# A change to a kernel

A Trainium2 kernel in Tile. Each change is traced through the code before it is run; then its result is given, and at the end why.

## The inputs

From the reference program:

~~~python
D_MODEL = 1024
BATCH = 1
SEQ = 128
DEPTH = 2
DEC_BATCH = 1
DEC_SEQ = 512
PAST_LEN = 128
GRID_W = 64
ROPE_THETA = 10000.0
Q_BLOCK = 128
EPS = 1e-6
MLA_HEADS = 8
MLA_NOPE = 64
MLA_ROPE = 32
MLA_V = 64
MLA_Q_LORA = 384
MLA_KV_LORA = 256
MLA_WIDTH = MLA_HEADS * MLA_V
MLA_SCALE = (MLA_NOPE + MLA_ROPE) ** -0.5
SWA_HEADS = 8
SWA_KV_HEADS = 2
SWA_DH = 64
SWA_WIDTH = SWA_HEADS * SWA_DH
WINDOW = 128
SWA_SCALE = SWA_DH ** -0.5
GDN_HEADS = 4
GDN_DK = 128
GDN_DV = 128
GDN_WIDTH = GDN_HEADS * GDN_DV
CONV_K = 3
GDN_CHUNK = 64
ATT_HEADS = 4
ATT_KV_HEADS = 2
ATT_DH = 128
ATT_WIDTH = ATT_HEADS * ATT_DH
ATT_SCALE = ATT_DH ** -0.5
L0_SPLIT = (MLA_Q_LORA, MLA_KV_LORA, MLA_ROPE, MLA_WIDTH, SWA_WIDTH, SWA_KV_HEADS * SWA_DH, SWA_KV_HEADS * SWA_DH, SWA_WIDTH)
L1_SPLIT = (GDN_HEADS * (2 * GDN_DK + GDN_DV), 2 * GDN_HEADS, 2 * GDN_HEADS, GDN_WIDTH, ATT_WIDTH, ATT_KV_HEADS * ATT_DH, ATT_KV_HEADS * ATT_DH, ATT_WIDTH)
L0_COLS = sum(L0_SPLIT)
NEG = -1e30
~~~

The reference program's inputs, by name, type and shape:

~~~text
x_prompt: float32 [1, 128, 1024]
x_sample: float32 [1, 512, 1024]
cache_l0_mla_ckv: float32 [1, 128, 256]
cache_l0_mla_krope: float32 [1, 128, 32]
cache_l0_swa_k: float32 [1, 128, 2, 64]
cache_l0_swa_v: float32 [1, 128, 2, 64]
state_l1_gdn: float32 [1, 2, 4, 128, 128]
cache_l1_attn_k: float32 [1, 128, 2, 128]
cache_l1_attn_v: float32 [1, 128, 2, 128]
c: float32 [1, 1024]
c_ctx: float32 [1024]
w_mod0: float32 [1024, 3072]
b_mod0: float32 [3072]
ln0: float32 [1024]
w_in0: float32 [1024, 2464]
mla_q_norm: float32 [384]
w_uq: float32 [384, 768]
mla_kv_norm: float32 [256]
w_ukv: float32 [256, 1024]
swa_sink: float32 [8]
w_out0: float32 [1024, 1024]
w_mod1: float32 [1024, 3072]
b_mod1: float32 [3072]
ln1: float32 [1024]
w_in1: float32 [1024, 3600]
gdn_conv: float32 [3, 1536]
gdn_a_log: float32 [2, 4]
gdn_dt_bias: float32 [2, 4]
gdn_norm: float32 [128]
att_q_norm: float32 [128]
att_k_norm: float32 [128]
w_out1: float32 [1024, 1024]
ln_f: float32 [1024]
~~~

## The kernel

This version passes the check below. Parts that the changes do not touch are left out, as marked.

~~~python
import math
from contextlib import ExitStack
import numpy as np
import concourse.bass as bass
import concourse.tile as tile
from concourse import mybir
from concourse._compat import with_exitstack
from concourse.masks import make_identity
F32 = mybir.dt.float32
F32R = mybir.dt.float32r
AF = mybir.ActivationFunctionType
ALU = mybir.AluOpType
# ... lines 13 to 17 left out
NTOK = 640
NT = 5
EPS = 1e-6
NEG = -1e30
MLA_SCALE = 96 ** -0.5
SWA_SCALE = 64 ** -0.5
ATT_SCALE = 128 ** -0.5
# ... lines 25 to 32 left out
class Kern:
    def __init__(self, ctx, tc, io):
        self.ctx, self.tc, self.nc, self.io = ctx, tc, tc.nc, io
        self.n = 0
        self.dve_share = 2
    def pool(self, name, bufs=1, space=None, ctx=None, side=None):
        kw = {} if space is None else {"space": space}
        if space is not DRAM:
            kw["reuse_waits"] = "tile"
        if side is not None:
            kw["side"] = side
        return (ctx or self.ctx).enter_context(self.tc.tile_pool(name=name, bufs=bufs, **kw))
    def t(self, pool, shape, tag, dt=F32, bufs=None):
        self.n += 1
        kw = {} if bufs is None else {"bufs": bufs}
        return pool.tile(list(shape), dt, tag=tag, name=f"{tag}_{self.n}", **kw)
    def setup(self):
# ... lines 50 to 52 left out
        self.dram = self.pool("dram", space=DRAM)
# ... lines 54 to 58 left out
    def banks(self, ctx, **roles):
        self.n += 1
        self.ps = self.pool(f"ps_{self.n}", space=PSUM, ctx=ctx)
        self.roles = roles
        for r in roles:
            self.acc2() if r == "S2" else self.acc1(r)
    def acc2(self):
        return self.t(self.ps, [128, 2, 512], "S2", bufs=self.roles["S2"])
    def acc1(self, role="tr"):
        if role not in self.roles:
            self.nb = getattr(self, "nb", 0) + 1
            role = ("sc", "tr", "sc", "tr", "sc", "o")[self.nb % 6]
        return self.t(self.ps, [128, 512], role, bufs=self.roles[role])
    def ranked(self, rank):
        def deco(f):
            def g(*a):
                with self.tc.high_priority(rank):
                    return f(*a)
            return g
        return deco
    def blk(self, role="tr"):
        return self.acc1(role).rearrange("p (a b) -> p a b", b=128)
    def load(self, out, src, eng=None):
        return (eng or self.nc.sync).dma_start(out=out, in_=src)
# ... lines 83 to 89 stand in the diff
        nc.tensor.matmul(out, ah, bh, start=start, stop=False)
        nc.tensor.matmul(out, ah, bl, start=False, stop=False)
        nc.tensor.matmul(out, al, bh, start=False, stop=stop)
    def transpose(self, out, in_):
        p = in_.shape[0]
        self.nc.tensor.transpose(out, in_, self.ident[:p, :p])
    def rstd(self, out, ssq, n):
        nc = self.nc
        w = out.shape[1]
        nc.gpsimd.tensor_scalar(out=out, in0=ssq, scalar1=1.0 / n, scalar2=EPS, op0=ALU.mult, op1=ALU.add)
        nc.gpsimd.tensor_tensor(out=out, in0=out, in1=self.nhalf[:, :w], op=ALU.pow)
    def sumsq(self, out, src, junk):
        self.nc.scalar.activation(out=junk, in_=src, func=AF.Square, accum_out=out)
    def unit(self, src, shape, whl=None):
        raw = self.t(self.wraw, [128] + shape, "wraw")
        self.load(raw, src)
        if isinstance(whl, tuple):
            hi, lo = whl
        else:
            hi = self.t(whl or self.whl, [128] + shape, "whi", F32R)
            lo = self.t(whl or self.whl, [128] + shape, "wlo", F32R)
        self.nu = getattr(self, "nu", 0) + 1
        self.split(raw, hi, lo, self.nc.gpsimd if self.nu % 3 == 0 else self.nc.vector)
        return hi, lo
    def unit_in(self, src, raw, hi, lo, eng):
        a, b = src.shape[1:]
        raw, hi, lo = (v[:, 0:a * b].rearrange("p (a b) -> p a b", b=b) for v in (raw, hi, lo))
        self.load(raw, src)
        self.split(raw, hi, lo, eng)
        return hi, lo
    def proj_tok(self, name, n, hT, use, order="k", us=None, pre=None):
        hh, hl = hT
# ... lines 122 to 153 left out
    def proj_col(self, src, hT, use):
        hh, hl = hT
        us = [self.unit(src[i], [4, 128]) for i in range(2)]
        ps = [self.acc1("pj")[:, 0:320] for _ in range(2)]
        for i in range(2):
            wh, wl = us[i]
            for f in range(2):
                r = slice(f * 320, f * 320 + 320)
                for k in range(4):
                    kk = 4 * i + k
                    self.mm3(ps[f], (wh[:, k, :], wl[:, k, :]), (hh[:, kk, r], hl[:, kk, r]), kk == 0, kk == KD - 1)
        use(ps)
# ... lines 166 to 169 left out
        self.sc = self.t(self.const, [128, 8, 32], "sc")
# ... lines 171 to 213 left out
    def mod_gate(self, m, c, role="tr"):
        mp = self.acc1(role)
        bias = self.t(m["pool"], [128, 256], "bmg", bufs=1)
        self.load(bias, self.io[f"bmg{m['l']}"][c])
        self.gemv_mm(m, self.io[f"w_mod{m['l']}"][4 + c], mp)
        ms = self.t(m["pool"], [128, 256], "ms", bufs=2)
        self.nc.vector.tensor_tensor(out=ms, in0=mp[:, 0:256], in1=bias, op=ALU.add)
        for k in range(2):
            for f in range(2):
                r = 32 * (2 * k + f)
                self.load(m["gate"][k, :, 512 * c + 256 * f:512 * c + 256 * f + 256], ms[r:r + 2, :])
# ... lines 225 to 232 left out
    def xhat(self, x, junk):
# ... lines 234 to 236 left out
        rs = self.t(self.small, [128, 1], "rs")
# ... lines 238 to 253 left out
    def softmax(self, S, shape, pool, scale, l, tag="P"):
# ... lines 255 to 260 left out
        src = S
# ... lines 262 to 265 left out
    def factors(self, L, rd, pool, tag="rB", bufs=1):
# ... lines 267 to 275 left out
        nh = n // NT
# ... lines 277 to 288 left out
    def layer0(self, m0, m1):
        nc, io = self.nc, self.io
        cact, cin, csw = ExitStack(), ExitStack(), ExitStack()
        cps = ExitStack()
        self.banks(cps, pj=5, tr=3)
# ... lines 294 to 330 left out
        hT = [Blocks(half(i + "0"), half(i + "1")) for i in "hl"]
# ... lines 332 to 335 left out
        def use_ta(t, ps):
# ... lines 337 to 344 left out
            rs = self.t(self.small, [128, 1], "rs")
# ... lines 346 to 398 left out
        def use_qk(j):
            def use(ps):
                X = self.t(tmp, [128, NTOK], "tX", bufs=3)
                for f in range(2):
                    self.evac(X[:, f * 320:f * 320 + 320], ps[f])
                if j == 4:
                    pt = self.acc1()
                    self.transpose(pt[:, 0:128], X[:, 0:128])
                    ko = self.t(tmp, [128, 128], "kbo")
                    for h in range(2):
                        nc.vector.tensor_copy(ko[:, 64 * h:64 * h + 64].rearrange("p (a x i) -> p x a i", a=2, x=2),
                                              pt[:, 64 * h:64 * h + 64].rearrange("p (x a i) -> p x a i", a=2, x=2))
                    self.load(io["swa_k"], ko)
                Xs = self.t(tmp, [128, NTOK], "Xs")
                for q in range(4):
                    self.load(Xs[32 * q:32 * q + 32, :], X[32 * (q ^ 1):32 * (q ^ 1) + 32, :])
                nc.vector.tensor_tensor(out=X, in0=X, in1=rb[:, 0, :], op=ALU.mult)
                nc.gpsimd.tensor_tensor(out=Xs, in0=Xs, in1=rb[:, 1, :], op=ALU.mult)
                nc.vector.tensor_tensor(out=X, in0=X, in1=Xs, op=ALU.add)
                if j < 4:
                    for g in range(2):
                        r, ro = slice(64 * g, 64 * g + 64), slice(64 - 64 * g, 128 - 64 * g)
                        self.split(X[r], qB[g][r, j, :], qB[g][ro, j, :], nc.gpsimd if g >= 1 else nc.vector)
                else:
                    Xv = X.rearrange("p (a b) -> p a b", b=128)
                    for g in range(2):
                        r = slice(64 * g, 64 * g + 64)
                        self.split(Xv[r, 0:1], kB[g][0][r, 0:1, :], kB[g][1][r, 0:1, :])
                        self.split(Xv[r, 1:5], kB[g][0][r, 2:6, :], kB[g][1][r, 2:6, :])
                        for i in range(2):
                            self.load(kB[g][i][64 - 64 * g:128 - 64 * g], kB[g][i][r], nc.gpsimd)
# ... lines 430 to 433 left out
        def use_tb(t, ps):
# ... lines 435 to 438 left out
            rs = self.t(self.small, [128, 1], "rs")
# ... lines 440 to 476 left out
        def use_z(z, j):
            def use(ps):
                for f in range(2):
                    nc.scalar.activation(out=z[:, j, f * 320:f * 320 + 320], in_=ps[f], func=AF.Silu)
# ... lines 481 to 511 left out
        cps = ExitStack()
        self.banks(cps, S2=2, pj=1, tr=2, o=1)
        self.dve_share = 2
        ptp = self.pool("swaPT", bufs=2, ctx=csw, side="right")
        KS = {0: (1, 4), 1: (1, 5), 2: (3, 7), 3: (4, 7)}
# ... lines 517 to 523 left out
        def swa_scores(j, u):
# ... lines 525 to 527 left out
            for q in ((0, 1) if u == 0 else (2, 3, 4)):
                S = self.acc2()
                if q == 4:
                    k0, k1, qs = 0, 1, slice(0, 128)
                else:
                    k0, k1 = KS[q]
# ... lines 534 to 557 left out
        def swa_values(j, u, Ps):
            o = self.acc1("o")
            q0 = 2 * u
# ... lines 561 to 589 left out
        def z_raw(j):
            def use(ps):
                for f in range(2):
                    self.evac(zA[:, j, f * 320:f * 320 + 320], ps[f])
# ... lines 594 to 596 left out
        def mla_setup():
            flat = lambda v: v.rearrange("p a b -> p (a b)")
# ... lines 599 to 613 left out
        def col3(w, cols, x, nk, half, use, wide=False):
# ... lines 615 to 620 left out
        def heads_q(j):
            Qj = Q[j % 2]
            def use_q(r, ps):
                for e in range(2):
                    p = slice(64 * e, 64 * e + 64)
                    self.split(ps[p], Qj[e][p, 0, r], Qj[e][p, 1, r])
            col3(uq[j // 2], slice((j % 2) * 128, (j % 2) * 128 + 128), cqT, 3, 320, use_q, j == 0)
            for e in range(2):
                r0 = 64 if e == 0 else 32
# ... lines 630 to 637 left out
        uq, uk, uv, Q, K = [], [], [], [], []
# ... lines 639 to 654 left out
        with cm:
# ... lines 656 to 659 left out
            V = self.t(vp, [128, 6, 512], "V")
            @self.ranked(50)
            def scores(j, u):
# ... lines 663 to 665 left out
                for q in (2 * u, 2 * u + 1):
                    qs = slice(128 + 128 * q, 256 + 128 * q)
                    for e in range(2):
                        Qe, Ke = Q[j % 2][e][0:96 + 32 * e], K[j % 2][e][0:96 + 32 * e]
                        S = self.acc2()
# ... lines 671 to 675 left out
                if u == 1:
                    for e in range(2):
                        Qe, Ke = Q[j % 2][e][0:96 + 32 * e], K[j % 2][e][0:96 + 32 * e]
                        S = self.acc2()[:, 0, :]
# ... lines 680 to 682 left out
            def values(j, u, Ps):
                o = self.acc1("o")
                hc = [slice((2 * j + e) * 64, (2 * j + e) * 64 + 64) for e in range(2)]
                rr = [slice(64 * e, 64 * e + 64) for e in range(2)]
# ... lines 687 to 744 left out
    def out_proj(self, l, yT, m, use_x, xsrc, pool, order=range(NT), mid=None):
# ... lines 746 to 748 left out
        for c in range(2):
# ... lines 750 to 753 left out
            for t in order:
# ... lines 755 to 760 left out
                ps = self.acc1("pj")
                for n, k in enumerate((4, 5, 6, 7, 0, 1, 2, 3)):
# ... lines 763 to 769 left out
    def layer1(self, m1, hT, chT, cps, wraw, whl, us_a):
        nc, io = self.nc, self.io
        c1 = ExitStack()
        self.dve_share = 2
        act = self.pool("l1act", ctx=c1)
        qD = [self.t(act, [128, 4, NTOK], f"qD{i}", F32R) for i in "hl"]
        kD = [self.t(act, [128, 2, 768], f"kD{i}", F32R) for i in "hl"]
        vD = [self.t(act, [128, 6, 256], f"vD{i}", F32R) for i in "hl"]
        KQ = self.t(act, [128, 2, 4, NTOK], "KQ")
        Vn = self.t(act, [128, NT, 512], "Vn")
        gab = self.t(act, [128, NT, 16], "gab")
        gc = self.t(act, [128, 2, NT, 4], "gc")
        sc = {k: self.t(act, [128, 2, NT, 4], f"s_{k}") for k in ("beta", "egc", "negc", "egl", "kdec")}
        rq = self.t(act, [128, NT, 4], "rq")
        zc_d = self.t(self.dram, [NT, 128, 512], "zc_d")
        zd_d = self.t(self.dram, [4, 128, NTOK], "zd_d")
# ... lines 786 to 792 stand in the diff
        self.wraw = wraw
        self.whl = whl
        wm = self.pool("wmod1", bufs=2, ctx=right, side="right")
        self.wmod = lambda: self.t(wm, [128, 512], "wmod")
        tmp = self.pool("l1tmp", bufs=2, ctx=right, side="right")
        t26 = lambda n=NTOK + 3: self.t(tmp, [128, NTOK + 3], "t26", bufs=6)[:, :n]
# ... lines 799 to 801 left out
        gqa = self.t(rp, [128, 128], "gqa")
        self.load(gk, io["att_k_norm"].partition_broadcast(128))
        self.load(gqa, io["att_q_norm"].partition_broadcast(128))
        rD = self.t(rp, [128, 2, 4, 64], "ropeD")
        self.load(rD, io["c_ropeD"])
        vc = t26(256)
        self.load(vc, io["cache_attn_v"])
        self.split(vc, vD[0][:, 5, :], vD[1][:, 5, :])
        ck = self.t(rp, [128, 2, 128], "ckd")
        self.load(ck, io["cache_attn_kT"])
        self.split(ck, kD[0][:, :, 640:768], kD[1][:, :, 640:768])
        def norm_rope(t, ps, nh, g):
            n = nh * 128
            q = t26(n)
            qv = q.rearrange("p (h d) -> p h d", d=128)
            pv = ps[:, :n].rearrange("p (h d) -> p h d", d=128)
            ss = self.t(self.small, [128, 4], "ssq4")[:, :nh]
            for h in range(nh):
                self.sumsq(ss[:, h:h + 1], pv[:, h, :], qv[:, h, :])
            self.rstd(ss, ss, 128)
            nc.vector.tensor_tensor(out=qv, in0=pv, in1=ss.unsqueeze(2).to_broadcast([128, nh, 128]), op=ALU.mult)
            nc.gpsimd.tensor_tensor(out=qv, in0=qv, in1=g.unsqueeze(1).to_broadcast([128, nh, 128]), op=ALU.mult)
            if t == 0:
                return q
            r, w = t26(n), t26(n)
            q5, r5, w5 = (v.rearrange("p (h a x i) -> p h a x i", a=2, x=2, i=32) for v in (q, r, w))
            for a in range(2):
                c = rD[:, 0, t - 1, 32 * a:32 * a + 32].unsqueeze(1).unsqueeze(1).to_broadcast([128, nh, 2, 32])
                s = rD[:, 1, t - 1, 32 * a:32 * a + 32].unsqueeze(1).to_broadcast([128, nh, 32])
                nc.vector.tensor_tensor(out=r5[:, :, a], in0=q5[:, :, a], in1=c, op=ALU.mult)
                for x in range(2):
                    nc.gpsimd.tensor_tensor(out=w5[:, :, a, x], in0=q5[:, :, a, 1 - x], in1=s, op=ALU.mult)
                nc.vector.tensor_tensor(out=r5[:, :, a, 0], in0=r5[:, :, a, 0], in1=w5[:, :, a, 0], op=ALU.subtract)
                nc.vector.tensor_tensor(out=r5[:, :, a, 1], in0=r5[:, :, a, 1], in1=w5[:, :, a, 1], op=ALU.add)
            return r
        @self.ranked(-50)
        def to_T(src, nh, dst, cs):
            pt = self.blk()
            for h in range(nh):
                self.transpose(pt[:, h, :], src[:, h * 128:(h + 1) * 128])
            self.split(pt[:, 0:nh, :], dst[0][:, :, cs], dst[1][:, :, cs])
# ... lines 843 to 849 left out
        cg = ExitStack()
        gp = self.pool("gpre", ctx=cg)
# ... lines 852 to 883 left out
        for d in range(2):
            nc.vector.tensor_copy(sc["beta"][:, d], z[:, :, 4 * d:4 * d + 4])
# ... lines 886 to 889 left out
        fl = lambda v: v.rearrange("p d n h -> p (d n h)")
        nc.vector.tensor_copy(fl(gc), pg[:, 0:40])
        nc.scalar.activation(out=fl(sc["egc"]), in_=pg[:, 0:40], func=AF.Exp)
        nc.scalar.activation(out=fl(sc["egl"]), in_=pg[:, 40:80], func=AF.Exp)
        nc.vector.tensor_scalar(out=fl(sc["negc"]), in0=fl(sc["egc"]), scalar1=-1.0, scalar2=None, op0=ALU.mult)
        kd = self.t(gp, [128, 40], "kd")
        nc.vector.tensor_tensor(out=kd, in0=pg[:, 40:80], in1=fl(gc), op=ALU.subtract)
        nc.scalar.activation(out=fl(sc["kdec"]), in_=kd, func=AF.Exp)
        pt = self.acc1()
# ... lines 899 to 908 stand in the diff
            xp = t26()
            for z in (0, 129, 642):
                nc.gpsimd.memset(xp[:, z:z + 1], 0.0)
            nc.scalar.copy(xp[:, 1:129], ps[0][:, 0:128])
            nc.vector.tensor_copy(xp[:, 130:322], ps[0][:, 128:320])
            nc.scalar.copy(xp[:, 322:642], ps[1])
            y = t26()[:, 0:641]
# ... lines 916 to 919 left out
        def silu2(o, y):
            nc.scalar.activation(out=o[:, 0:128], in_=y[:, 0:128], func=AF.Silu)
            nc.scalar.activation(out=o[:, 128:640], in_=y[:, 129:641], func=AF.Silu)
        def nat(src):
            r = []
            for n0, nn in ((0, 1), (1, 4)):
                pv = self.blk()
                for i in range(nn):
                    self.transpose(pv[:, i, :], src[:, (n0 + i) * 128:(n0 + i + 1) * 128])
                r.append((n0, nn, pv[:, 0:nn, :]))
            return r
        def use_conv(c, h):
            def use(ps):
                xp, y = conv(ps, c)
                junk = self.t(tmp, [128, 128], "junk", bufs=1)
                if c < 4:
                    silu2(KQ[:, 1, h, :], y)
                    sq = xp[:, 0:NTOK]
                    nc.scalar.activation(out=sq, in_=KQ[:, 1, h, :], func=AF.Square)
                    pv = self.acc1()
                    for n in range(NT):
                        nc.tensor.matmul(pv[:, n:n + 1], sq[:, n * 128:n * 128 + 128], ones[:, 0:1], start=True, stop=True)
                    nc.vector.tensor_copy(rq[:, :, h], pv[:, 0:NT])
                    return
                o = xp[:, 0:NTOK]
                silu2(o, y)
                if c >= 8:
                    for n0, nn, pv in nat(o):
                        nc.vector.tensor_copy(Vn[:, n0:n0 + nn, h * 128:(h + 1) * 128], pv)
                    return
                ssk = self.t(self.small, [128, NT], "ssk")
                pvs = nat(o)
                for n0, nn, pv in pvs:
                    for i in range(nn):
                        self.sumsq(ssk[:, n0 + i:n0 + i + 1], pv[:, i, :], junk)
                self.rstd(ssk, ssk, 1)
                Kn = y[:, 0:NTOK]
                Kv = Kn.rearrange("p (a b) -> p a b", b=128)
                for n0, nn, pv in pvs:
                    nc.vector.tensor_tensor(out=Kv[:, n0:n0 + nn], in0=pv,
                                            in1=ssk[:, n0:n0 + nn].unsqueeze(2).to_broadcast([128, nn, 128]), op=ALU.mult)
                self.load(kn_d[h], Kv)
                for n0, nn, pv in nat(Kn):
                    self.evac(KQ[:, 0, h, n0 * 128:(n0 + nn) * 128].rearrange("p (a b) -> p a b", b=128), pv)
            return use
        Dms = {}
# ... lines 966 to 978 stand in the diff
                for i in range(nn):
                    cs = slice((n0 + i) * 128, (n0 + i) * 128 + 128)
                    nc.tensor.matmul(g[:, i], KQ[:, 0, h, cs], KQ[:, :, h, cs], start=True, stop=True)
                G.append((n0, nn, g))
            for d in range(2):
                Dm = Dms[h][:, d]
                Lt = self.t(gp, [128, NT, 128], "LA", bufs=3)
                At = self.t(gp, [128, NT, 128], "LA", bufs=3)
                for n0, nn, g in G:
                    for i in range(nn):
                        n = n0 + i
                        nc.vector.scalar_tensor_tensor(out=Lt[:, n, :], in0=g[:, i, 0, :], scalar=sc["beta"][:, d, n, h:h + 1],
# ... lines 991 to 1093 stand in the diff
                                         start=True, stop=True, tile_position=(w * f, w * g))
                for f, g in prs:
                    nc.vector.tensor_copy(M1[sl(g), :, sl(f)], ps[sl(g), :, sl(f)])
                yield
                for f, g in prs:
                    for h in range(4):
# ... lines 1100 to 1106 stand in the diff
                                             start=True, stop=True, tile_position=(w * g, w * g))
                    for f, g in prs:
                        nc.scalar.activation(out=Tn[sl(g), :, sl(f)], in_=p2[sl(g), :, sl(f)], func=AF.Copy, scale=-1.0)
                    yield
# ... lines 1111 to 1116 stand in the diff
        seen = set()
        S0 = []
        for d in range(2):
            S = self.t(op, [128, 4, 128], f"S{d}", bufs=2)
            self.load(S, io["state"][d])
            S0.append(S)
        gn = self.t(op, [128, 128], "gnorm")
        self.load(gn, io["gdn_norm"].partition_broadcast(128))
        def bc(v, d, n):
            return v[:, d, n, :].unsqueeze(2).to_broadcast([128, 4, 128])
        def add_o(n, v, eng):
            if n in seen:
                eng.tensor_tensor(out=O[n], in0=v, in1=O[n], op=ALU.add)
# ... lines 1130 to 1132 left out
        def step(d, n, S, last):
# ... lines 1134 to 1136 left out
            self.load(flat(At), A_d[d, n])
            if S is not None:
                ks = self.blk("sc")
                for h in range(4):
                    nc.tensor.matmul(ks[:, h, :], KQ[:, 0, h, cs], S[:, h, :], start=True, stop=True)
                yield
                R = self.t(tp, [128, 4, 128], "R0")
                for h in range(4):
                    nc.vector.scalar_tensor_tensor(out=R[:, h, :], in0=ks[:, h, :], scalar=sc["negc"][:, d, n, h:h + 1],
                                                   in1=Vv[:, h, :], op0=ALU.mult, op1=ALU.add)
                qs = self.blk("sc")
# ... lines 1148 to 1161 left out
            S2 = None
            if not last or S is None:
                Kd = self.t(tp, [128, 4, 128], "Kd")
                self.load(Kd, kn_d[:, :, n, :].rearrange("h p e -> p h e"))
                nc.gpsimd.tensor_tensor(out=Kd, in0=Kd, in1=bc(sc["kdec"], d, n), op=ALU.mult)
                sn = self.blk("sc")
                for h in range(4):
                    nc.tensor.matmul(sn[:, h, :], Kd[:, h, :], vn[:, h, :], start=True, stop=True)
                yield
                S2 = self.t(op, [128, 4, 128], f"S{d}", bufs=2)
                if S is None:
                    nc.scalar.copy(S2, sn)
                else:
                    for h in range(4):
                        nc.vector.scalar_tensor_tensor(out=S2[:, h, :], in0=S[:, h, :], scalar=sc["egl"][:, d, n, h:h + 1],
                                                       in1=sn[:, h, :], op0=ALU.mult, op1=ALU.add)
            av = self.blk("sc")
            for h in range(4):
                nc.tensor.matmul(av[:, h, :], At[:, h, :], vn[:, h, :], start=True, stop=True)
            yield
            add_o(n, av, nc.vector)
            if S is None:
                self.load(io["gdn_state"][d].rearrange("h k e -> k h e"), S2)
            else:
                S0[d] = S2
        def done(n):
            ss = self.t(self.small, [128, 4], "sso")
            junk = self.t(tp, [128, 128], "ojunk", bufs=1)
            z = self.t(tp, [128, 4, 128], "zc")
            self.load(flat(z), zc_d[n])
            for h in range(4):
                nc.scalar.activation(out=junk, in_=O[n][:, h, :], func=AF.Square, scale=rq[:, n, h:h + 1], accum_out=ss[:, h:h + 1])
            self.rstd(ss, ss, 128)
            nc.vector.tensor_tensor(out=ss, in0=ss, in1=rq[:, n, :], op=ALU.mult)
            nc.gpsimd.tensor_tensor(out=z, in0=z, in1=gn.unsqueeze(1).to_broadcast([128, 4, 128]), op=ALU.mult)
# ... lines 1197 to 1211 stand in the diff
                run(*lv(i + 2))
            if i == 2:
                done(2)
                done(3)
        run(*st(4))
        for n in (1, 4, 0):
            done(n)
        rd = self.t(self.dram, [4, NT, 128], "rdA")
        pp = self.pool("attP", bufs=7, ctx=ca, side="right")
        ptp = self.pool("attPT", bufs=2, ctx=ca, side="right")
        @self.ranked(-25)
        def scores(h):
            g = h // 2
            Ps = []
            L = self.t(self.small, [128, NT], "La", bufs=2)
            for q in range(4):
                S = self.acc2()
                qs = slice(128 + 128 * q, 256 + 128 * q)
                for (a, b) in ((0, 0), (0, 1), (1, 0)):
                    for f in range(2):
                        nc.tensor.matmul(S[:, f, 0:320], qD[a][:, h, qs], kD[b][:, g, 128 + 320 * f:448 + 320 * f],
                                         start=(a + b == 0), stop=(a == 1))
                Ps.append(self.softmax(S[:, :, 0:320], [2, 320], pp, ATT_SCALE, L[:, 1 + q:2 + q]))
            S = self.acc2()[:, 0, :]
            self.mm3(S[:, 0:128], [a[:, h, 0:128] for a in qD], [a[:, g, 0:128] for a in kD], True, True)
            return Ps, self.softmax(S[:, 0:128], [128], pp, ATT_SCALE, L[:, 0:1], tag="P0"), L
        nxt = scores(0)
        for h in range(4):
            g = h // 2
            Ps, P0, L = nxt
            rB = self.factors(L, rd[h], ptp)
# ... lines 1243 to 1247 left out
            for s in range(5):
# ... lines 1249 to 1252 left out
                self.split(pt, *x)
                self.mm3(o, [v[:, 1 + s, g * 128:g * 128 + 128] for v in vD], x, s == 0, s == 4)
# ... lines 1255 to 1257 left out
            x = [self.t(ptp, [128, 128], f"PS{i}", F32R, bufs=1) for i in "hl"]
            self.split(pt[:, 0:128], *x)
            o = self.acc1("o")
            self.mm3(o[:, 0:128], [v[:, 0, g * 128:g * 128 + 128] for v in vD], x, True, True)
            self.gated(o, z, slice(0, 128))
            nc.gpsimd.tensor_tensor(out=z, in0=z, in1=rB, op=ALU.mult)
            self.split(z, yA[0][:, h, :], yA[1][:, h, :], nc.gpsimd)
        cs_.close()
        ca.close()
        yG = [self.t(act, [128, 4, NTOK], f"qD{i}", F32R) for i in "hl"]
        def late(n):
            pv = self.blk()
# ... lines 1270 to 1272 left out
            self.split(pv, yG[0][:, :, cs], yG[1][:, :, cs])
        xs = {(t, c): self.t(up, [128, 512], f"U{c}{t}") for t in range(NT) for c in range(2)}
        w1 = [self.t(act, [128, 2, 512], f"kD{i}", F32R) for i in "hl"]
        w2 = self.t(act, [128, 4, 2, 512], "KQ", F32R)
        c1.push(cps.pop_all())
        return yG, yA, late, c1, xs, tuple(w1), w2, lp, self.t(act, [128, 2, 1024], "Vn")
def build(ctx, tc, io, stop=None):
    K = Kern(ctx, tc, io)
    nc = K.nc
    K.setup()
    K.mods_setup()
# ... lines 1284 to 1290 stand in the diff
    chT, cps = ExitStack(), ExitStack()
    K.banks(cps, pj=5, tr=3)
    hp = K.pool("l1h", ctx=chT, side="right")
    hT = [K.t(hp, [128, 8, NTOK], f"hU{i}", F32R) for i in "hl"]
    with ExitStack() as cw:
        K.wraw = K.pool("wraw2", bufs=2, ctx=cw)
        K.whl = K.pool("whl2", bufs=4, ctx=cw)
        xp = K.pool("xh1", bufs=2, ctx=cw)
        wa = K.pool("whl1", bufs=5, ctx=chT, side="right")
        wr = K.pool("wraw1", bufs=2, ctx=chT, side="right")
        us_a = []
        def mid():
            us_a.extend(K.unit(io["w1a"][i], [2, 272], wa) for i in range(4))
        zt = K.t(xp, [128, 129], "zt", bufs=1)
# ... lines 1305 to 1313 stand in the diff
            K.sumsq(ssq, x, xh)
            rs = K.t(K.small, [128, 1], "rs")
            K.rstd(rs, ssq, D)
            nc.vector.tensor_scalar(out=xh, in0=x, scalar1=rs, scalar2=None, op0=ALU.mult)
            K.norm_T(t, xh, m1, hT, th)
        K.out_proj(0, [yT[0], yT[1]], m0, use_x, lambda t: io["x"][t], xp, mid=mid)
    cy.close()
    K.ctx = ctx
    yG, yA, late, c1, xs, w1, w2, lp, g = K.layer1(m1, hT, chT, cps, wr, wa, us_a)
    with ExitStack() as cw:
        K.wraw = K.pool("wraw3", bufs=2, ctx=cw, side="right")
        K.whl = K.pool("whl3", bufs=4, ctx=cw, side="right")
        fp = K.pool("fin", bufs=2, ctx=cw)
        g = K.gate(m1, fp, g)
        lnf = K.t(fp, [128, 1024], "lnf", bufs=1)
        K.load(lnf, io["ln_f"].partition_broadcast(128))
        y = lambda i, k, cs: (yG if k < 4 else yA)[i][:, k % 4, cs]
        ss = K.t(fp, [128, NT, 2], "ss", bufs=1)
        order = (2, 3, 1, 4, 0)
        for t in order:
# ... lines 1334 to 1336 left out
        pss = dict(zip(order, (pss[:, 0, :], pss[:, 1, :], *(K.acc1("sc") for _ in range(3)))))
# ... lines 1338 to 1341 left out
        for c in range(2):
# ... lines 1343 to 1350 left out
            for t in order:
# ... lines 1352 to 1364 left out
                if c == 1:
                    rs = K.t(K.small, [128, 1], "rs")
# ... lines 1367 to 1373 left out
def rope_cs(n_tok, rot):
    q = rot // 4
    inv = (np.float32(10000.0) ** (-np.arange(q, dtype=np.float32) / np.float32(q))).astype(np.float32)
    t = np.arange(n_tok)
    pos = np.stack([t // 64, t % 64], axis=-1).astype(np.float32)
    ang = pos[:, :, None] * inv
    return np.cos(ang).astype(np.float32), np.sin(ang).astype(np.float32)
def consts():
    o = {}
    f = np.float32
    c, s = rope_cs(512, 32)
    a = np.zeros((128, 2, 640), f)
    a[:, 0, :128] = 1.0
    cc, ss = c.reshape(512, 16).T, s.reshape(512, 16).T
    for h in range(8):
        a[16 * h:16 * h + 16, 0, 128:] = cc
        a[16 * h:16 * h + 16, 1, 128:] = ss
    o["c_ropeA"] = a
    o["c_ropeK"] = np.ascontiguousarray(np.stack([c, s]).reshape(2, 4, 128, 16).transpose(2, 0, 1, 3))
    c, s = rope_cs(512, 64)
    b = np.zeros((128, 2, 640), f)
    b[:, 0, :128] = 1.0
    cc, ss = c.reshape(512, 32).T, s.reshape(512, 32).T
    for q in range(4):
        b[32 * q:32 * q + 32, 0, 128:] = cc
        b[32 * q:32 * q + 32, 1, 128:] = -ss if q % 2 == 0 else ss
    o["c_ropeB"] = b
    c, s = rope_cs(512, 128)
    o["c_ropeD"] = np.ascontiguousarray(np.stack([c, s]).reshape(2, 4, 128, 64).transpose(2, 0, 1, 3))
    a_, b_ = np.arange(128)[:, None], np.arange(128)[None, :]
    lo = np.where(b_ - a_ >= 0, 0.0, NEG).astype(f)
    up = np.where(b_ - a_ <= 0, 0.0, NEG).astype(f)
    z = np.zeros((128, 128), f)
# ... lines 1407 to 1413 stand in the diff
        for kk in range(2):
            for g in range(2):
                selT[32 * (2 * kk + fh) + g, fh, g] = 1.0
    o["c_selT"] = selT
    return o
def layout(inp):
    A = {k: np.asarray(v) for k, v in inp.items()}
    o = consts()
    cont = np.ascontiguousarray
    def tokw(w, kb=1):
        n = w.shape[1]
        return cont(w.reshape(8 // kb, kb, 128, n).transpose(0, 2, 1, 3))
    def colw(w):
        m = w.shape[1] // 128
        return cont(w.reshape(2, 4, 128, m, 128).transpose(3, 0, 2, 1, 4))
    def kw(w):
        k = w.shape[0] // 128
        return cont(w.reshape(k, 128, w.shape[1]).transpose(1, 0, 2))
    def vT(v):
        return cont(v.reshape(-1, 128).T)
    o["x"] = cont(np.concatenate([A["x_prompt"].reshape(1, 128, 1024), A["x_sample"].reshape(4, 128, 1024)]))
    o["cvec"] = cont(np.stack([A["c"].reshape(8, 128).T, A["c_ctx"].reshape(8, 128).T], axis=-1))
    for l in range(2):
        w = A[f"w_mod{l}"]
        w = np.concatenate([w[:, :2048].reshape(1024, 2, 4, 256).transpose(0, 2, 1, 3).reshape(1024, 2048), w[:, 2048:]], axis=1)
        o[f"w_mod{l}"] = cont(w.reshape(8, 128, 6, 512).transpose(2, 0, 1, 3))
        o[f"bmT{l}"] = cont(A[f"b_mod{l}"][:2048].reshape(2, 8, 128).transpose(2, 0, 1))
        b = np.zeros((2, 4, 32, 256), np.float32)
# ... lines 1442 to 1452 left out
    order = [0, 4, 1, 5, 2, 6, 3, 7]
# ... lines 1454 to 1499 left out
    io = {}
    for k, a in arrays.items():
        io[k] = nc.dram_tensor("in_" + k, a.shape, mybir.dt.from_np(a.dtype), kind="ExternalInput").ap()
    for k, s in {**OUTS, **dict(extra_outs)}.items():
        io[k] = nc.dram_tensor("out_" + k, s, F32, kind="ExternalOutput").ap()
# ... lines 1505 to 1517 left out
~~~

## The check

Each version is built for the chip and then run in the instruction-level simulator with its race detector on. The run must end, and the outputs must be finite and agree with the reference within bounds. A version can fail by a data race, a semaphore race, a deadlock, NaN or inf, wrong values, a read of memory that it has not written, or a refusal by the build. The simulator fills memory that was never written with NaN and refuses most reads of bytes that still belong to an earlier tile. Tile gives a tile its slot at its first write; tiles of one tag take their slots in the order in which the code first writes them, while other ready work may be reordered; a deadlock over slots is found when the kernel is built.

## Change 1, to the kernel above

~~~diff
--- before.py
+++ after.py
@@ -83,7 +83,9 @@
     def split(self, src, hi, lo, lo_eng=None):
         nc = self.nc
         self.last_hi = nc.scalar.activation(out=hi, in_=src, func=AF.Copy)
-        (lo_eng or nc.vector).tensor_tensor(out=lo, in0=src, in1=hi.bitcast(F32), op=ALU.subtract)
+        i = (lo_eng or nc.vector).tensor_tensor(out=lo, in0=src, in1=hi.bitcast(F32), op=ALU.subtract)
+        if lo_eng is not nc.gpsimd:
+            self.last_lo = i
     def mm3(self, out, lhs, rhs, start, stop):
         nc = self.nc
         (ah, al), (bh, bl) = lhs, rhs
@@ -786,7 +788,8 @@
         kn_d = self.t(self.dram, [4, 128, NT, 128], "kn_d")
         A_d = self.t(self.dram, [2, NT, 128, 512], "A_d")
         L_d = self.t(self.dram, [2, NT, 4, 129, 128], "L_d")
-        gc_d = self.t(self.dram, [2, NT, 4, 128], "gc_d")
+        LT_d = [self.t(self.dram, [2, NT, n, 128, 32], f"LT_d{n}") for n in (3, 1)]
+        gc_d = self.t(self.dram, [2, 4, NT, 128], "gc_d")
         ut_d = self.ut_d
         right = ExitStack()
         rp = self.pool("l1in", ctx=right, side="right")
@@ -899,10 +902,11 @@
         self.transpose(pt[0:40, 0:128], fl(gc))
         gcT = self.t(gp, [40, 128], "gcT")
         nc.vector.tensor_copy(gcT, pt[0:40, 0:128])
-        self.load(gc_d.rearrange("d n h c -> (d n h) c"), gcT)
-        def diag(x, d, r0=0, nr=32, c0=0, nc_=32):
+        for d in range(2):
+            self.load(gc_d[d].rearrange("h n c -> n h c"), gcT[20 * d:20 * d + 20])
+        def diag(x, d, r0=0, rs=1, nr=32):
             a = x[d]
-            return bass.AP(tensor=a.tensor, offset=a.offset + 128 * r0 + c0, ap=[[32 * 128 + 32, 16 * NT], [128, nr], [1, nc_]])
+            return bass.AP(tensor=a.tensor, offset=a.offset + 128 * r0, ap=[[4128, 4 * NT * a.shape[1]], [128 * rs, nr], [1, 32]])
         def full(x, d, n):
             return x[d, n, :, 0:128, :].rearrange("h s c -> s h c")
         def conv(ps, c):
@@ -966,13 +970,15 @@
         def decay(h):
             Dm = Dms[h] = self.t(gp, [128, 2, NT, 128], "Dm", bufs=2)
             for d in range(2):
-                self.load(Dm[:, d], gc_d[d, :, h, :].partition_broadcast(128))
+                self.load(Dm[:, d].rearrange("p n c -> p (n c)"), gc_d[d, h].rearrange("n c -> (n c)").partition_broadcast(128))
                 for n in range(NT):
                     nc.vector.scalar_tensor_tensor(out=Dm[:, d, n, :], in0=Dm[:, d, n, :], scalar=gc[:, d, n, h:h + 1], in1=ngm[:, d, :],
                                                    op0=ALU.subtract, op1=ALU.add)
             nc.scalar.activation(out=Dm, in_=Dm, func=AF.Exp)
-        @self.ranked(-200)
-        def gram(h):
+        def gram(h, rank=-200):
+            with self.tc.high_priority(rank):
+                gram_(h)
+        def gram_(h):
             G = []
             for n0, nn in ((0, 1), (1, 2), (3, 2)):
                 g = self.acc1().rearrange("p (n x c) -> p n x c", n=2, x=2)
@@ -991,103 +997,76 @@
                                                        in1=Dm[:, n, :], op0=ALU.mult, op1=ALU.mult)
                     nc.vector.tensor_tensor(out=At[:, n0:n0 + nn], in0=g[:, 0:nn, 1, :], in1=Dm[:, n0:n0 + nn], op=ALU.mult)
                 self.load(L_d[d, :, h, 0:128, :].rearrange("n s c -> s n c"), Lt)
+                LT = self.t(gp, [128, NT, 32], "LT", bufs=2)
+                for b in range(4):
+                    r = slice(32 * b, 32 * b + 32)
+                    if d == 1:
+                        nc.vector.transpose(out=LT[r], in_=Lt[r, :, r])
+                    else:
+                        nc.scalar.copy(LT[r], Lt[r, :, r])
+                self.load(LT_d[h // 3][d, :, h % 3].rearrange("n s c -> s n c"), LT)
                 self.load(A_d[d, :, :, h * 128:(h + 1) * 128].rearrange("n s c -> s n c"), At)
+        def sub(h0, nh, rs, Lb, Ub, w0):
+            np_ = 4 * nh * NT
+            for q in range(rs):
+                p = 2 * np_ * q
+                self.load(Lb[p:p + 2 * np_], LT_d[nh == 1].rearrange("d n h (b r) c -> (d n h b) r c", r=32))
+                self.load(Ub[p:p + 2 * np_], io["c_eye32"][q:32 + rs // 3:rs].partition_broadcast(2 * np_))
+            for c in range(31):
+                na, nn = c // rs + 1, 31 - c
+                w = w0[:, 0:na * nn].rearrange("p (r c) -> p r c", c=nn)
+                nc.vector.tensor_tensor(out=w, in0=Ub[:, 0:na, c:c + 1].to_broadcast([2 * np_ * rs, na, nn]),
+                                        in1=Lb[:, c:c + 1, c + 1:32].to_broadcast([2 * np_ * rs, na, nn]), op=ALU.mult)
+                nc.vector.tensor_tensor(out=Ub[:, 0:na, c + 1:32], in0=Ub[:, 0:na, c + 1:32], in1=w, op=ALU.subtract)
+            for q in range(rs):
+                k = -(-(32 - q) // rs)
+                for d in range(2):
+                    p = 2 * np_ * q + np_ * d
+                    self.load(diag(ut_d[nh == 1], d, q, rs, k), Ub[p:p + np_, 0:k])
         decay(0)
         decay(1)
-        for h in range(4):
-            for c in (4 + h, h, 8 + h):
-                self.proj_col(io["w1c"][c], hT, use_conv(c, h))
-            if h:
-                gram(h - 1)
-                if h < 3:
-                    decay(h + 1)
-            if h < 2:
-                self.mod_gate(m1, h, "pj")
-        gram(3)
-        rqf = rq.rearrange("p n h -> p (n h)")
-        self.rstd(rqf, rqf, 1)
-        nc.vector.tensor_scalar(out=rqf, in0=rqf, scalar1=ATT_SCALE, scalar2=None, op0=ALU.mult)
-        Lb = []
-        for d in range(2):
-            b = self.t(gp, [128, 2, NT, 128], "Dm", bufs=2).rearrange("p a b c -> p (a b c)")
-            Lb.append(b[0:80, 0:1024].rearrange("p (r c) -> p r c", c=32))
-            self.load(Lb[d], diag(L_d, d))
-        R0 = 12
-        parts = []
-        for d in range(2):
-            rows = [range(0, R0), range(R0, 32)] if d == 0 else [range(32 - R0, 32), range(0, 32 - R0)]
-            for e, (eng, rr) in enumerate(zip((nc.vector, nc.gpsimd), rows)):
-                Ub = (self.t(gp, [128, NT, 128], "LA", bufs=3).rearrange("p a b -> p (a b)")[0:80] if e else
-                      self.t(gp, [80, R0 * 32], f"Ub{d}")).rearrange("p (r c) -> p r c", c=32)
-                self.load(Ub, io["c_eye32"][rr[0]:rr[-1] + 1].partition_broadcast(80))
-                parts.append((d, eng, rr, Ub, self.t(gp, [80, (240, 121)[e]], f"wb{d}{e}")))
-        for i in range(31):
-            for d, eng, rr, Ub, w0 in parts:
-                c = i if d == 0 else 31 - i
-                r = [k - rr[0] for k in rr if (k <= c if d == 0 else k >= c)]
-                if not r:
-                    continue
-                r = slice(r[0], r[-1] + 1)
-                cc = slice(c + 1, 32) if d == 0 else slice(0, c)
-                nr, nn = r.stop - r.start, cc.stop - cc.start
-                w = w0[:, 0:nr * nn].rearrange("p (r c) -> p r c", c=nn)
-                eng.tensor_tensor(out=w, in0=Ub[:, r, c:c + 1].to_broadcast([80, nr, nn]),
-                                  in1=Lb[d][:, c:c + 1, cc].to_broadcast([80, nr, nn]), op=ALU.mult)
-                eng.tensor_tensor(out=Ub[:, r, cc], in0=Ub[:, r, cc], in1=w, op=ALU.subtract)
-        for d, eng, rr, Ub, _ in parts:
-            self.load(diag(ut_d, d, rr[0], len(rr)), Ub)
-        cg.close()
-        def use_q(t, ps):
-            r = norm_rope(t, ps, 4, gqa)
-            to_T(r, 4, qD, slice(t * 128, t * 128 + 128))
         def use_zc(t, ps):
             zz = t26(512)
             nc.scalar.activation(out=zz, in_=ps, func=AF.Silu)
             self.load(zc_d[t], zz)
-        self.proj_tok("w1z", 512, hT, use_zc)
-        self.proj_tok("w1q", 512, hT, use_q)
-        def use_v(t, ps):
-            self.split(ps[:, 0:256], vD[0][:, t, :], vD[1][:, t, :])
-            if t == 0:
-                vo = t26(256)
-                nc.scalar.copy(vo, ps[:, 0:256])
-                self.load(io["attn_v"], vo)
-        self.proj_tok("w1v", 256, hT, use_v, order="t")
-        def use_zd(j):
-            def use(ps):
-                zz = t26(NTOK)
-                for f in range(2):
-                    nc.scalar.activation(out=zz[:, f * 320:f * 320 + 320], in_=ps[f], func=AF.Silu)
-                self.load(zd_d[j], zz)
-            return use
-        for j in range(4):
-            self.proj_col(io["w1c"][12 + j], hT, use_zd(j))
-        right.close()
-        chT.close()
-        cps.close()
-        ypA = self.pool("l1yA", side="right")
-        yA = [self.t(ypA, [128, 4, NTOK], f"yA{i}", F32R) for i in "hl"]
-        cps = ExitStack()
-        self.banks(cps, S2=1, tr=2, o=1, sc=3)
-        self.dve_share = 2
+        def sub0():
+            sub(0, 3, 1, *(self.t(gp, [120, 32, 32], i) for i in ("Lb", "Ub")), self.t(gp, [120, 256], "wb"))
+        def sub1():
+            with self.tc.issue_after(self.last_lo.ins):
+                b = [self.t(gp, [128, 2, NT, 128], "Dm", bufs=2).rearrange("p a b c -> p (a b c)")[0:120] for _ in range(2)]
+                sub(3, 1, 3, b[1][:, 0:1024].rearrange("p (r c) -> p r c", c=32), b[0][:, 0:352].rearrange("p (r c) -> p r c", c=32),
+                    b[0][:, 352:])
+        do = {"k": lambda h: self.proj_col(io["w1c"][4 + h], hT, use_conv(4 + h, h)),
+              "q": lambda h: self.proj_col(io["w1c"][h], hT, use_conv(h, h)),
+              "v": lambda h: self.proj_col(io["w1c"][8 + h], hT, use_conv(8 + h, h)),
+              "m": lambda h: self.mod_gate(m1, h, "pj"), "g": lambda h: gram(h, 0 if h == 3 else -200), "d": decay,
+              "s": lambda p: sub1() if p else sub0(), "z": lambda _: self.proj_tok("w1z", 512, hT, use_zc)}
+        for e in "k0 q0 v0 m0 k1 q1 v1 g0 d2 m1 k2 q2 v2 g1 d3 k3 q3 g2 s0 v3 g3 z0 s1".split():
+            do[e[0]](int(e[1]))
+        rqf = rq.rearrange("p n h -> p (n h)")
+        self.rstd(rqf, rqf, 1)
+        nc.vector.tensor_scalar(out=rqf, in0=rqf, scalar1=ATT_SCALE, scalar2=None, op0=ALU.mult)
+        cg.close()
         lp = self.pool("glev", bufs=2, ctx=c1)
         up = self.pool("gU", ctx=c1)
         U = {(d, n): self.t(up, [128, 4, 128], f"U{d}{n}") for d in range(2) for n in range(NT)}
-        ca, cs_ = ExitStack(), ExitStack()
-        def level(d, n):
+        def level(d, n, *roles):
             Un = U[d, n]
             Tn = self.t(lp, [128, 4, 128], "Tn")
             Lt = self.t(lp, [128, 4, 128], "Ltl")
             M1 = self.t(lp, [128, 4, 128], "M1")
+            V, W = (Un, Tn) if d == 0 else (Tn, Un)
             self.load(Lt, full(L_d, d, n))
-            self.load(Un, full(ut_d, d, n))
-            nc.vector.transpose(out=flat(Tn), in_=flat(Un))
+            self.load(V[:, 0:3], full(ut_d[0], d, n))
+            self.load(V[:, 3:4], full(ut_d[1], d, n))
+            nc.vector.transpose(out=flat(W), in_=flat(V))
+            yield
             for w in (32, 64):
                 prs = [(0, 1), (2, 3)] if w == 32 else [(0, 1)]
                 if d == 1:
                     prs = [(b, a) for a, b in prs]
                 sl = lambda i: slice(w * i, w * i + w)
-                ps = self.blk("sc")
+                ps = self.blk(roles[0] if roles else "sc")
                 for f, g in prs:
                     for h in range(4):
                         nc.tensor.matmul(ps[sl(g), h, sl(f)], Lt[sl(f), h, sl(g)], Tn[sl(f), h, sl(f)],
@@ -1100,7 +1079,7 @@
                         nc.tensor.matmul(ps[sl(f), h, sl(g)], M1[sl(g), h, sl(f)], Un[sl(g), h, sl(g)],
                                          start=True, stop=True, tile_position=(w * g, w * f))
                 if w == 32:
-                    p2 = self.blk("sc")
+                    p2 = self.blk(roles[1] if roles else "sc")
                     for f, g in prs:
                         for h in range(4):
                             nc.tensor.matmul(p2[sl(g), h, sl(f)], Un[sl(g), h, sl(g)], M1[sl(g), h, sl(f)],
@@ -1111,6 +1090,46 @@
                 for f, g in prs:
                     nc.scalar.activation(out=Un[sl(f), :, sl(g)], in_=ps[sl(f), :, sl(g)], func=AF.Copy, scale=-1.0)
         flat = lambda v: v.rearrange("p a b -> p (a b)")
+        chunk = lambda d, i: 1 + i if d == 0 else 4 - i
+        def run(*gens):
+            gens = list(gens)
+            while gens:
+                gens = [g for g in gens if next(g, self) is None]
+        lv = lambda i, *r: [level(d, chunk(d, i) if i < 4 else 0, *r) for d in range(2)]
+        def use_q(t, ps):
+            r = norm_rope(t, ps, 4, gqa)
+            to_T(r, 4, qD, slice(t * 128, t * 128 + 128))
+        def use_v(t, ps):
+            self.split(ps[:, 0:256], vD[0][:, t, :], vD[1][:, t, :])
+            if t == 0:
+                vo = t26(256)
+                nc.scalar.copy(vo, ps[:, 0:256])
+                self.load(io["attn_v"], vo)
+        def use_zd(j):
+            def use(ps):
+                zz = t26(NTOK)
+                for f in range(2):
+                    nc.scalar.activation(out=zz[:, f * 320:f * 320 + 320], in_=ps[f], func=AF.Silu)
+                self.load(zd_d[j], zz)
+            return use
+        pre, done_lv = {}, []
+        def preload(i):
+            pre[i] = lv(i, "tr", ("pj"))
+            for g in pre[i]:
+                next(g)
+        do.update({"q": lambda _: self.proj_tok("w1q", 512, hT, use_q), "v": lambda _: self.proj_tok("w1v", 256, hT, use_v, order="t"),
+                   "Z": lambda j: self.proj_col(io["w1c"][12 + j], hT, use_zd(j)), "p": preload, "L": lambda i: (run(*pre.pop(i)), done_lv.append(i))})
+        for e in "q0 v0 Z0 Z1 p0 Z2 Z3".split():
+            do[e[0]](int(e[1]))
+        right.close()
+        chT.close()
+        cps.close()
+        ypA = self.pool("l1yA", side="right")
+        yA = [self.t(ypA, [128, 4, NTOK], f"yA{i}", F32R) for i in "hl"]
+        cps = ExitStack()
+        self.banks(cps, S2=1, tr=2, o=1, sc=3)
+        self.dve_share = 2
+        ca, cs_ = ExitStack(), ExitStack()
         op = self.pool("gscan", ctx=c1)
         tp = self.pool("gstmp", bufs=2, ctx=cs_)
         O = [self.t(op, [128, 4, 128], f"O{n}") for n in range(NT)]
@@ -1197,15 +1216,10 @@
             for h in range(4):
                 nc.vector.scalar_tensor_tensor(out=O[n][:, h, :], in0=O[n][:, h, :], scalar=ss[:, h:h + 1], in1=z[:, h, :],
                                                op0=ALU.mult, op1=ALU.mult)
-        chunk = lambda d, i: 1 + i if d == 0 else 4 - i
-        def run(*gens):
-            gens = list(gens)
-            while gens:
-                gens = [g for g in gens if next(g, self) is None]
-        lv = lambda i: [level(d, chunk(d, i) if i < 4 else 0) for d in range(2)]
         st = lambda i: [step(d, chunk(d, i) if i < 4 else 0, S0[d] if i < 4 else None, i >= 3) for d in range(2)]
-        run(*lv(0))
-        run(*lv(1))
+        for i in range(2):
+            if i not in done_lv:
+                run(*(pre.pop(i) if i in pre else lv(i)))
         for i in range(4):
             run(*st(i))
             if i < 3:
@@ -1284,7 +1298,7 @@
     mp = K.pool("mods")
     m0, m1 = K.mods(0, mp), K.mods(1, mp)
     x1 = K.t(K.dram, [NT, 128, 1024], "x1d")
-    K.ut_d = K.t(K.dram, [2, NT, 4, 129, 128], "ut_d")
+    K.ut_d = [K.t(K.dram, [2, NT, n, 129, 128], f"ut_d{n}") for n in (3, 1)]
     cy = ExitStack()
     K.ctx = cy
     yT = K.layer0(m0, m1)
@@ -1305,9 +1319,10 @@
         nc.gpsimd.memset(zt, 0.0)
         def use_x(t, x):
             with K.tc.issue_after(K.load(x1[t], x).ins):
-                fl = K.ut_d.rearrange("d n h s c -> (d n h s c)").rearrange("(p i x) -> p i x", p=128, x=516)
-                for y in range(2):
-                    K.load(fl[:, 2 * t + y, :].rearrange("p (a b) -> p a b", b=129), zt.unsqueeze(1).to_broadcast([128, 4, 129]))
+                for u in K.ut_d:
+                    nh = u.shape[2]
+                    fl = u.rearrange("d n h s c -> (d n h s c)").rearrange("(p i x) -> p i x", p=128, x=2 * nh * 129)
+                    K.load(fl[:, t, :].rearrange("p (a b) -> p a b", b=129), zt.unsqueeze(1).to_broadcast([128, 2 * nh, 129]))
             th = K.t(xp, [128, 1024], "th1")
             xh = K.t(xp, [128, 1024], "xh")
             ssq = K.t(K.small, [128, 1], "ssq")
@@ -1407,7 +1422,7 @@
     o["c_mask"] = np.ascontiguousarray(np.stack([lo, up], axis=1))
     o["c_tri"] = np.ascontiguousarray(np.stack([a_ <= b_, a_ >= b_], axis=1).astype(f))
     o["c_ngm"] = np.ascontiguousarray(np.where(np.stack([a_ <= b_, a_ >= b_], axis=1), 0.0, NEG).astype(f))
-    o["c_eye32"] = np.eye(32, dtype=f)
+    o["c_eye32"] = np.eye(33, 32, dtype=f)
     o["c_zero"] = np.zeros((32, 2, 768), f)
     selT = np.zeros((128, 2, 2), f)
     for fh in range(2):
~~~

### Trace

1. Hunks in order.
- `split`: records `last_lo` for non-GpSimd lo ops.
- DRAM: new `LT_d` `[2,5,n,128,32]` for n=3,1; `gc_d` becomes `[2,4,5,128]`.
- `gc_d` is stored per d; `diag` gets a row step `rs` and a count from `a.shape[1]`.
- `decay` loads one contiguous 640 row; `gram` takes a rank.
- `gram_` writes tile `LT` (bufs=2) and stores to `LT_d`. New `sub` replaces the old solve, with tiles `Lb`, `Ub`, `wb` or two `Dm` slots. New string order. `lp` and `up` open before the q/v/zd projections. `level` loads into V, transposes into W, then yields.
- `p2` role becomes selectable.
- `preload`, a second string, then the pool closes and new banks.
- `run(*(pre.pop(i) ...))`.
- `ut_d` is split into 3+1 heads, with new zero fills.
- `c_eye32` becomes 33×32.

2. `gc_d`. `fl(gc)` is ordered (d n h), so `gcT[20d:20d+20]` holds rows (n h). The destination `"h n c -> n h c"` walks n, h, c, which matches. The load `gc_d[d,h]` gives (n c), 640 contiguous values, equal to `Dm[:, d]` flattened. The side that steps is DRAM, so the SBUF partition rule is kept.

3. `LT`. For d=0, `nc.scalar.copy(LT[r], Lt[r,:,r])` copies diagonal block b, shape [32,5,32], on the same partitions. For d=1 the DVE transposes 32×32 blocks, five per call, starting at partitions 0/32/64/96. All 128 partitions are written before the store. h=0..2 go to `LT_d[0][d,:,h]`, h=3 to `LT_d[1][d,:,0]`. The old d=0 loop used columns `c+1:32` of row c and d=1 used `0:c`, so transposing d=1 gives it the d=0 form. The solve then yields inv(I+L)^T for d=1.

4. `sub0`: nh=3, rs=1, np_=60. `Lb[0:120]` is loaded from (d n h b) = 2·5·3·4 = 120 blocks. `io["c_eye32"][0:32:1]` gives 32 rows. c=0: na=1, nn=31. c=15: na=16, nn=16, 256 = width of `wb`. c=30: na=31, nn=1. Rows 0..c are updated, as in the old `k <= c`. Stores: k=32, partitions 0:60 and 60:120. `g0 g1 g2` precede `s0`, so `LT_d[0]` is complete in program order.

5. `sub1`: nh=1, rs=3, np_=20. `Lb[40q:40q+40]` is loaded three times. Eye slices `[0:33:3]`, `[1:33:3]`, `[2:33:3]` give 11 rows each: 0..30, 1..31, 2..32. Row 32 is zero in `np.eye(33,32)`. `Ub` is 352/32 = 11 rows. c=0: na=1. c=15: na=6, nn=16, 96. c=30: na=11, nn=1. Scratch is 1280−352 = 928 wide, disjoint from `Ub`. Do rows with index above c get damaged? Their entry at column c is 0, since a row k only has entries from column k on, so they subtract zero, provided `Lb` is finite. Is a row k≤c missed? Its local index is (k−q)//3 ≤ c//3 < na. Store counts: q=0, ceil(32/3)=11; q=1, ceil(31/3)=11; q=2, 10, which drops row 32. Both inputs of each op start at partition 0.

6. `diag` bounds. `x[d]` has shape [5,nh,129,128], so the count is 20·nh = np_. Four steps of 4128 give 16512 = 129·128, one (n,h) block. For q=1 the last row is 1+30 = 31 inside the 32-block. The last address in block 3 is 3·4128+128·31+31 = 16383 < 16512. No element is named twice.

7. Zero fill. `ut_d3` holds 2·5·3·129·128 elements; with p=128 and x=774, i=5. `ut_d1` has x=258, i=5. t=0..4 covers both, so the off-diagonal parts read by `full` are zero.

8. `level` orientation. Old: Un=U, Tn=blockwise U^T. For d=1 `ut_d` now holds U^T; V=Tn receives it and W=Un gets the transpose, U. For d=0 nothing changes. The two loads cover heads 0:3 and 3:4. `flat` is defined before `preload` first runs the generator.

9. `Dm` slots (bufs=2). Writes: Dm0, Dm1, d2 after g0, d3 after g1, then `b`. Readers g2 and g3 precede `s1`. `b[1]` (Lb) is written first, then `b[0]`; each takes a slot at first write once gram has released one. `issue_after(last_lo)` points at the last split of `z0`, earlier in program order, with no dependence on `sub1`. No cycle forms there.

10. `run` sentinel. `next(g, self) is None` continues on a bare yield; the extra yield only shifts the interleave. `done_lv` stays empty because the string has no `L`.

11. `preload(0)`. `lv(0,"tr",("pj"))` passes the roles "tr" and "pj". Only the part up to the first `yield` is traced: `Tn`, `Ltl`, `M1` from `lp` (bufs=2, two generators, two slots each). `M1` is written later, which fixes its slot then. The remainder runs after `self.banks(cps, S2=1, tr=2, o=1, sc=3)`, so `self.blk` uses the new pool. "tr" is a role with 2 banks. "pj" is absent, so `acc1` takes `("sc","tr","sc","tr","sc","o")[self.nb % 6]`.

12. Can that rotation deadlock? Traced order at w=32: d0 writes psA (tr), yields; d1 writes psB (tr), yields. d0 resumes: further matmuls, then `p2`A, its activation, yield; d1 likewise; then d0's final activation reads `ps`. The line before the second matmul group is left out, so whether `ps` is reallocated there is not printed.
Reading one, `ps` reused: psA and psB hold both tr banks until the final activations. A `p2` drawn as "tr" would then need a release. For p2B, psA's last reader does not depend on p2B, since it needs only psA, and it is ready work that may be reordered; p2A similarly depends on neither release being traced first. The scheduler resolves it.
Reading two, reallocated (as "sc" or `roles[0]`): psA is released after the `M1` copy. The second-group tiles again end in activations that read only themselves. Those activations write Un[f,g] while p2's matmuls read Un[g,g], disjoint regions; even with whole-tile ordering, p2A could take "tr" only at two of six values of `nb`, and the value is not derivable from the printed lines. A cycle is possible, not shown.

13. Pools. `lp` and `up` now open after `cg.close()` while `right` and `chT` (right side) live. `up` is 10×2048 = 20480 B and `lp` 3×2×2048 = 12288 B, 32 KiB. `gp` held Dm 10240, LA 7680, LT 1280, Lb, Ub 8192, wb 1024 and more, near 28–30 KiB plus old extras, and is closed first. `gp` itself drops Ub0/1 and wb (about 6 KiB) and gains about 10.5 KiB. The total cannot be formed because parts of the other pools are left out. The left stack order act, lp, up is kept, since `gp` closes first.

14. Weighing. The index arithmetic, zero fill and orientation close. What remains is possible only: SBUF space, a slot cycle from the "pj" fallback, or a builder objection to the strided 3D DVE transpose. The riskiest new access is the rs=3 store, closed by `k = -(-(32 - q) // rs)` with the 33-row eye. The forecast is a pass, with a build refusal next most likely.

Verdict before the run: it passes the check (chance of passing: 62 in 100).

### Result

The version passed the check.

## Why change 1 passed

A near version read memory that it had not written, or went out of bounds:

~~~text
RuntimeError: Attempt to read data for sbuf tensor Dm_1323_6841 (id: 917) accessed memory that's potentially conflicting with
  - Dm_1226_6210 (line 48, 
~~~

From that version to this one:

~~~diff
--- before.py
+++ after.py
@@ -1012,6 +1012,5 @@
                 p = 2 * np_ * q
                 self.load(Lb[p:p + 2 * np_], LT_d[nh == 1].rearrange("d n h (b r) c -> (d n h b) r c", r=32))
-                k = -(-(32 - q) // rs)
-                self.load(Ub[p:p + 2 * np_, 0:k], io["c_eye32"][q::rs].partition_broadcast(2 * np_))
+                self.load(Ub[p:p + 2 * np_], io["c_eye32"][q:32 + rs // 3:rs].partition_broadcast(2 * np_))
             for c in range(31):
                 na, nn = c // rs + 1, 31 - c
@@ -1424,5 +1423,5 @@
     o["c_tri"] = np.ascontiguousarray(np.stack([a_ <= b_, a_ >= b_], axis=1).astype(f))
     o["c_ngm"] = np.ascontiguousarray(np.where(np.stack([a_ <= b_, a_ >= b_], axis=1), 0.0, NEG).astype(f))
-    o["c_eye32"] = np.eye(32, dtype=f)
+    o["c_eye32"] = np.eye(33, 32, dtype=f)
     o["c_zero"] = np.zeros((32, 2, 768), f)
     selT = np.zeros((128, 2, 2), f)
~~~

The tightest place is the load of `Ub` in `sub1` (rs=3). `Ub` has 352/32 = 11 rows on 120 partitions and lies in a recycled `Dm` slot. The column loop uses na = c//3+1 on all 120 partitions at once, so at c=30 it reads `Ub[:, 0:11, ...]`.

The near version loaded only `Ub[..., 0:k]` from a 32-row eye. For q=2, k = 10 (rows 2, 5, .., 29), so local row 10 on partitions 80:120 was never written. The message names two `Dm` tiles, which fits: `Dm_1323` is likely `b[0]` and `Dm_1226` likely an earlier `decay` tile. The deciding rule is the check's and the message's: most reads of bytes that still belong to an earlier tile are refused, this one among them.

This version loads `io["c_eye32"][q:32 + rs // 3:rs]` from `np.eye(33, 32)`, 11 rows for each q, so row 10 of q=2 receives the zero row 32. The store still takes `0:k` and drops it. The passing kernel before the change had no such row, since each `Ub` was loaded whole and `r` stayed within it.

On a chip (not run) the near version's stale row would be rewritten only from itself and `Lb`, and never stored, so the outputs would likely be unaffected. The simulator pass does not settle chip behaviour.

The trace in hindsight. The forecast was right. Step 5 decided it: "give 11 rows each", the zero row 32, na=11 at c=30, and the store count 10 for q=2. It did not note that these rows sit in a recycled `Dm` slot, and step 14 named the rs=3 store as riskiest, whereas the near version failed on the loop's read.

No step's numbers are false.

Step 12 says falsely that the line before the second matmul group is left out. Lines 1094 to 1099 and the diff's hunk at 1100 are consecutive: the `yield`, two `for` lines, then `nc.tensor.matmul(ps[sl(f), h, sl(g)], ...`. So `ps` is reused, its reading one holds, and reading two is void. The rest of step 12 rested on the unprinted value of `nb` and a guess ("The scheduler resolves it"); step 13 could not form the space total. The pass settles, for the build and simulator, the three open doubts: the "pj" fallback cycle, SBUF space and the strided DVE transpose.

To carry over. Where rows are dealt over partition groups with a stride and one instruction covers all groups, compare the largest row count the loop reads with the count each group's load writes. A group whose load writes fewer rows than the loop reads needs the missing rows written too, here by a padded row, or a read of its own that stops at the rows its load writes.
